# A change to a kernel

A Trainium2 kernel in Tile for eight cores. Each change is traced through the code before it is run; then its result is given, and at the end why.

## The inputs

From the reference program:

~~~python
D_MODEL = 1024
BATCH = 1
SEQ = 256
DEPTH = 1
GRID_W = 64
DA_HEADS = 4
DA_HEAD_DIM = 64
DA_V_DIM = 2 * DA_HEAD_DIM
DA_WIDTH = DA_HEADS * DA_V_DIM
Q_BLOCK = 128
ROPE_THETA = 10000.0
NA_HEADS = 8
NA_HEAD_DIM = 64
NA_WIDTH = NA_HEADS * NA_HEAD_DIM
NA_KH_MAX = 8
NA_KW = 16
N_BRANCHES = 2
IN_COLS = 3 * DA_WIDTH + 3 * NA_WIDTH + N_BRANCHES * D_MODEL
IN_SPLITS = (DA_WIDTH, 2 * DA_WIDTH, 3 * DA_WIDTH,
             3 * DA_WIDTH + NA_WIDTH, 3 * DA_WIDTH + 2 * NA_WIDTH,
             3 * DA_WIDTH + 3 * NA_WIDTH)
N_EXPERTS = 32
TOP_K = 4
D_EXPERT = 1024
SWIGLU_ALPHA = 1.702
SWIGLU_LIMIT = 7.0
MOE_BLOCK = 256
LN_EPS = 1e-5
RMS_EPS = 1e-5
DEEPNORM_ALPHA = (2 * DEPTH) ** 0.25
DEEPNORM_BETA = (8 * DEPTH) ** -0.25
kernel_name = "hybrid_diffattn_natten_moe_deepnorm"
~~~

The reference program's inputs, by name, type and shape, before any split over the cores:

~~~text
x: bfloat16 [1, 256, 1024]
w_in: bfloat16 [1, 1024, 5120]
b_in: bfloat16 [1, 5120]
lambda_q1: bfloat16 [1, 64]
lambda_k1: bfloat16 [1, 64]
lambda_q2: bfloat16 [1, 64]
lambda_k2: bfloat16 [1, 64]
subln_g: bfloat16 [1, 128]
rpb: bfloat16 [1, 8, 15, 31]
w_branch_da: bfloat16 [1, 512, 1024]
w_branch_na: bfloat16 [1, 512, 1024]
w_out: bfloat16 [1, 1024, 1024]
ln1_g: bfloat16 [1, 1024]
ln1_b: bfloat16 [1, 1024]
w_router: bfloat16 [1, 1024, 32]
b_router: bfloat16 [1, 32]
w_mlp1: bfloat16 [1, 32, 1024, 2048]
b_mlp1: bfloat16 [1, 32, 2048]
w_mlp2: bfloat16 [1, 32, 1024, 1024]
b_mlp2: bfloat16 [1, 32, 1024]
ln2_g: bfloat16 [1, 1024]
ln2_b: bfloat16 [1, 1024]
~~~

## The kernel

This version passes the check below. Parts that the changes do not touch are left out, as marked.

~~~python
import numpy as np
import concourse.bass as bass
from concourse import mybir
BF = mybir.dt.bfloat16
F32 = mybir.dt.float32
ALU = mybir.AluOpType
ACT = mybir.ActivationFunctionType
AX = mybir.AxisListType
ALL8 = ("core_a", "core_b", "hbm")
GROUPS = [list(range(8))]
ALPHA = float(2.0 ** 0.25)
LAM_INIT = 0.2
EPS = 1e-5
BIG = 512.0
def input_shard_spec():
    return {
        "rpb": (None, ALL8, None, None),
        "w_branch_da": (None, None, ALL8),
        "w_branch_na": (None, None, ALL8),
        "w_out": (None, None, ALL8),
        "w_mlp1": (None, ALL8, None, None),
        "b_mlp1": (None, ALL8, None),
        "w_mlp2": (None, ALL8, None, None),
        "b_mlp2": (None, ALL8, None),
    }
def _consts():
    import ml_dtypes
    P = 128
    ident = np.eye(P, dtype=np.float32)
# ... lines 30 to 37 left out
    pos = np.arange(256, dtype=np.float64).reshape(128, 2).T.reshape(-1)
    inv = 10000.0 ** (-np.arange(0, 64, 2, dtype=np.float64) / 64)
    ang = pos[None, :] * inv[:, None]
    cos = np.tile(np.cos(ang), (4, 1))
    sin = np.tile(np.sin(ang), (4, 1))
# ... lines 43 to 47 left out
    mask = np.concatenate([np.tile(mask[m::2].reshape(32, 32, 2).transpose(0, 2, 1).reshape(32, 64)[::-1], (4, 1)) for m in range(2)], axis=1)
    iota = np.tile(np.arange(256, dtype=np.float32)[None, :], (P, 1))
# ... lines 50 to 55 left out
    return np.concatenate(list(parts.values()), axis=1).astype(ml_dtypes.bfloat16), offs
def kernel(tc, ins, outs):
    nc = tc.nc
    out = outs[0]
    P = 128
# ... lines 61 to 67 left out
    with contextlib.ExitStack() as stack:
        cp = stack.enter_context(tc.sbuf_pool(name="cp", bufs=1))
        w1p = stack.enter_context(tc.sbuf_pool(name="w1p", bufs=18))
        w2p = stack.enter_context(tc.sbuf_pool(name="w2p", bufs=20))
        ysp = stack.enter_context(tc.sbuf_pool(name="ysp", bufs=4))
        tp = stack.enter_context(tc.sbuf_pool(name="tp", bufs=10))
        sp = stack.enter_context(tc.sbuf_pool(name="sp", bufs=2))
        psp = stack.enter_context(tc.psum_pool(name="psp", bufs=8))
        def psum(dt=F32, name="ps"):
            n = 512 if dt == F32 else 1024
            return psp.tile([P, n], dt, name=name, tag="ps")
        x_sb = cp.tile([P, 2, 1024], BF, name="x_sb", tag="tA")
        x = ins["x"]
        nc.sync.dma_start(out=x_sb[:], in_=x[0].rearrange("(p c) d -> p c d", c=2))
        const = cp.tile([P, const_np.shape[1]], BF, name="const")
        ca = offs["perm"][1]
        nc.scalar.dma_start(out=const[:, 0:ca], in_=const_dram[:, 0:ca])
        def cst(n):
            a, b = offs[n]
            return const[:, a:b]
        ident, perm, lst = cst("ident"), cst("perm"), cst("lst")
        w_in = ins["w_in"]
        wda = cp.tile([P, 8, 3, 128], BF, name="wda", tag="tB")
        wna = cp.tile([P, 8, 3, 64], BF, name="wna", tag="tE")
        wgt = cp.tile([P, 8, 2, 128], BF, name="wgt", tag="tC")
# ... lines 93 to 104 left out
        b40 = cp.tile([40, 128], BF, name="b40")
        nc.scalar.dma_start(out=b40[:], in_=b_in[0].rearrange("(h c) -> h c", c=128))
        b80 = cp.tile([80, 64], BF, name="b80")
        nc.scalar.dma_start(out=b80[:], in_=b_in[0].rearrange("(h c) -> h c", c=64))
        bv = cp.tile([P, 192], BF, name="bv")
# ... lines 110 to 113 left out
        toep = cp.tile([P, 4, 66], BF, name="toep")
# ... lines 115 to 117 left out
        lamt = cp.tile([P, 4, 64], BF, name="lamt")
        for i, n in enumerate(["lambda_q1", "lambda_q2", "lambda_k1", "lambda_k2"]):
            nc.gpsimd.dma_start(out=lamt[:, i, :], in_=bass_bcast(ins[n][0:1, :], P))
        subg = cp.tile([P, 1], BF, name="subg")
        nc.gpsimd.dma_start(out=subg[:], in_=ins["subln_g"][0, :].rearrange("(p o) -> p o", o=1))
        wbda = cp.tile([P, 4, 128], BF, name="wbda")
        nc.sync.dma_start(out=wbda[:], in_=ins["w_branch_da"][0].rearrange("(h p) c -> p h c", p=P))
        wbna = cp.tile([64, 8, 128], BF, name="wbna")
        nc.sync.dma_start(out=wbna[:], in_=ins["w_branch_na"][0].rearrange("(h p) c -> p h c", p=64))
        wo = cp.tile([P, 8, 128], BF, name="wo")
        nc.sync.dma_start(out=wo[:], in_=ins["w_out"][0].rearrange("(j p) c -> p j c", p=P))
        wr = cp.tile([P, 8, 32], BF, name="wr")
        nc.gpsimd.dma_start(out=wr[:], in_=ins["w_router"][0].rearrange("(j p) c -> p j c", p=P))
        gb = cp.tile([16, 128], BF, name="gb")
        nc.gpsimd.dma_start(out=gb[0:8, :], in_=ins["ln1_g"][0].rearrange("(j p) -> j p", p=P))
        nc.gpsimd.dma_start(out=gb[8:16, :], in_=ins["ln1_b"][0].rearrange("(j p) -> j p", p=P))
        brt = cp.tile([P, 32], BF, name="brt")
        nc.gpsimd.dma_start(out=brt[:], in_=bass_bcast(ins["b_router"][0:1, :], P))
        gbs = cp.tile([P, 2, 128], BF, name="gbs")
        for i, n in enumerate(["ln1_g", "ln1_b"]):
            nc.gpsimd.dma_start(out=gbs[:, i, :], in_=bass_bcast(ins[n][0].rearrange("(j p) -> j p", p=P)[bass.ds(pp_, 1), :], P))
        b1 = cp.tile([4, 2048], BF, name="b1")
        nc.gpsimd.dma_start(out=b1[:], in_=ins["b_mlp1"][0])
        b2 = cp.tile([4, 1024], BF, name="b2")
        nc.gpsimd.dma_start(out=b2[:], in_=ins["b_mlp2"][0])
        g2 = cp.tile([P, 2, 256], BF, name="g2")
        for i, n in enumerate(["ln2_g", "ln2_b"]):
            src = bass.AP(tensor=ins[n][0:1, 0:1].tensor, offset=0, ap=[[0, 32], [256, 4], [1, 256]])
            nc.gpsimd.dma_start(out=g2[:, i, :], in_=src)
        W1, W2 = ins["w_mlp1"], ins["w_mlp2"]
        w1t, w2t = {}, {}
        flow = []
        def stream(dst, src, size):
            d = nc.sync.dma_start(out=dst, in_=src)
            flow.append((d, size))
            back, i = size, len(flow) - 2
            while i >= 0 and back + flow[i][1] <= 6:
                back += flow[i][1]
                i -= 1
            if i >= 0:
                tc.add_manual_dep(d.ins, flow[i][0].ins.name, mybir.DependencyInfo(mybir.DependencyClass.Sync, mybir.DependencyReason.DATA), reason="bounded queue")
        for e in range(4):
            for j in range(8):
                t = w1p.tile([P, 2048], BF, name="w1t", tag="w1t")
                stream(t[:], W1[0, e, j * P:(j + 1) * P, :], 2)
                w1t[e, j] = t
            for m in range(8):
                t = w2p.tile([P, 1024], BF, name="w2t", tag="w2t")
                stream(t[:], W2[0, e, m * P:(m + 1) * P, :], 1)
                w2t[e, m] = t
        ones = cp.tile([P, 128], BF, name="ones")
        nc.vector.memset(ones[:], 1.0)
        nhalf = cp.tile([P, 2], F32, name="nhalf")
        nc.vector.memset(nhalf[:], -0.5)
        bdf = cp.tile([P, 128], F32, name="bdf")
        nc.gpsimd.tensor_copy(bdf[:], cst("bd"))
        oneh = cp.tile([4, 4, 256], BF, name="oneh")
        nc.vector.memset(oneh[:], 1.0)
        nc.vector.tensor_tensor(out=oneh[:], in0=oneh[:], in1=ident[0:4, 0:4].unsqueeze(2).to_broadcast([4, 4, 256]), op=ALU.mult)
        bias_na = cp.tile([P, 2, 256], BF, name="bias_na")
# ... lines 178 to 187 left out
        ball = cp.tile([P, 40], F32, name="ball")
        nc.vector.tensor_copy(ball[:], pbt[:, 0:40])
        ball64 = cp.tile([64, 80], F32, name="ball64")
        nc.vector.tensor_copy(ball64[:], pbt[0:64, 64:144])
        bcol = cp.tile([P, 6], F32, name="bcol")
# ... lines 193 to 199 left out
        lprod = tp.tile([P, 2, 64], F32, name="lprod", tag="t1k")
        nc.vector.tensor_tensor(out=lprod[:], in0=lamt[:, 0:2, :], in1=lamt[:, 2:4, :], op=ALU.mult)
        lsum = cp.tile([P, 2], F32, name="lsum")
        nc.vector.tensor_reduce(out=lsum[:], in_=lprod[:], axis=AX.X, op=ALU.add)
        lexp = cp.tile([P, 2], F32, name="lexp")
        nc.scalar.activation(lexp[:], lsum[:], ACT.Exp)
        neglam = cp.tile([P, 1], F32, name="neglam")
        nc.vector.scalar_tensor_tensor(out=neglam[:], in0=lexp[:, 1:2], scalar=-LAM_INIT, in1=lexp[:, 0:1], op0=ALU.add, op1=ALU.subtract)
        sg02 = cp.tile([P, 1], F32, name="sg02")
        nc.vector.tensor_scalar(out=sg02[:], in0=subg[:], scalar1=1.0 - LAM_INIT, scalar2=None, op0=ALU.mult)
        xT = cp.tile([P, 8, 256], BF, name="xT", tag="tD")
# ... lines 211 to 217 left out
        xs = cp.tile([P, 256], F32, name="xs")
# ... lines 219 to 223 left out
        qk = tp.tile([P, 2, 256], BF, name="qk", tag="t1k")
# ... lines 225 to 232 left out
        v_sb = cp.tile([P, 2, 192], BF, name="v_sb")
# ... lines 234 to 238 left out
        qn = cp.tile([64, 2, 256], BF, name="qn")
# ... lines 240 to 243 left out
        t1 = tp.tile([P, 2, 256], BF, name="t1", tag="t1k")
        nc.vector.tensor_tensor(out=t1[:], in0=qk[:], in1=cst("cos").unsqueeze(1).to_broadcast([P, 2, 256]), op=ALU.mult)
        t2 = tp.tile([P, 2, 256], BF, name="t2", tag="t1k")
        nc.vector.tensor_tensor(out=t2[:], in0=psr[:].rearrange("p (s t) -> p s t", s=2), in1=cst("sin").unsqueeze(1).to_broadcast([P, 2, 256]), op=ALU.mult)
        kr = tp.tile([P, 256], BF, name="kr", tag="t1k")
        nc.vector.tensor_tensor(out=kr[:], in0=t1[:, 1, :], in1=t2[:, 1, :], op=ALU.add)
        qr = tp.tile([P, 128], BF, name="qr", tag="t1k")
# ... lines 251 to 253 left out
        mx = cp.tile([P, 2], F32, name="mx")
        nmx = cp.tile([P, 2], F32, name="nmx")
        sums = cp.tile([P, 2], F32, name="sums")
        pp = tp.tile([P, 2, 256], BF, name="pp", tag="t1k")
# ... lines 258 to 262 left out
        rs = cp.tile([P, 2], F32, name="rs")
        nc.vector.reciprocal(rs[:], sums[:])
        rl = cp.tile([P, 1], F32, name="rl")
        nc.vector.tensor_tensor(out=rl[:], in0=rs[:, 1:2], in1=neglam[:], op=ALU.mult)
        wa = tp.tile([P, 256], BF, name="wa", tag="t1k")
        nc.vector.tensor_scalar(out=wa[:], in0=pp[:, 0, :], scalar1=rs[:, 0:1], scalar2=None, op0=ALU.mult)
        ww = tp.tile([P, 256], BF, name="ww", tag="t1k")
# ... lines 270 to 273 left out
        wT = tp.tile([P, 2, 128], BF, name="wT", tag="t1k")
# ... lines 275 to 278 left out
        sq = tp.tile([P, 128], F32, name="sq", tag="t1k")
        ssq = cp.tile([P, 1], F32, name="ssq")
        nc.scalar.activation(sq[:], pso[:, 0:128], ACT.Square, accum_out=ssq[:])
        msq = cp.tile([P, 1], F32, name="msq")
        nc.vector.tensor_scalar(out=msq[:], in0=ssq[:], scalar1=1.0 / 128, scalar2=EPS, op0=ALU.mult, op1=ALU.add)
        rr = cp.tile([P, 1], F32, name="rr")
        nc.gpsimd.tensor_tensor(out=rr[:], in0=msq[:], in1=nhalf[:, 0:1], op=ALU.pow)
        oa = tp.tile([P, 128], BF, name="oa", tag="t1k")
        nc.vector.tensor_scalar(out=oa[:], in0=pso[:, 0:128], scalar1=rr[:], scalar2=None, op0=ALU.mult)
        pat = psum(BF, "pat")
        nc.tensor.transpose(pat[:, 0:128], oa[:], ident)
        aT = cp.tile([P, 128], BF, name="aT")
        nc.vector.tensor_scalar(out=aT[:], in0=pat[:, 0:128], scalar1=sg02[:], scalar2=None, op0=ALU.mult)
        aall = cp.tile([P, 8, 128], BF, name="aall")
        with tc.collective(replica_groups=GROUPS, shared_outs=[aall[:]], sems=1) as cc:
            inc = cc.remote_dma_broadcast_einops(aall[:], aT[:], remote_sem=cc.sems[0], repeat="R p f -> S p R f")
            cc.wait_inc(cc.sems[0], inc, acquire=[aall[:]])
        ns = psum(name="ns")
        nmax = cp.tile([P, 2], F32, name="nmax")
        nneg = cp.tile([P, 2], F32, name="nneg")
        nsum = cp.tile([P, 2], F32, name="nsum")
        pn = tp.tile([P, 2, 256], BF, name="pn", tag="t1k")
# ... lines 301 to 308 left out
        nrec = cp.tile([P, 2], F32, name="nrec")
        nc.vector.reciprocal(nrec[:], nsum[:])
        pnn = tp.tile([P, 2, 256], BF, name="pnn", tag="t1k")
# ... lines 312 to 317 left out
        pT = tp.tile([P, 2, 256], BF, name="pT", tag="t1k")
        nc.vector.tensor_copy(pT[:].rearrange("p k q -> p (k q)"), pnt[:, 0:512])
        psnb = psum(name="psnb")
        for k in range(2):
            nc.tensor.matmul(psnb[0:64, 0:256], v_sb[:, k, 128:192], pT[:, k, :], start=(k == 0), stop=(k == 1))
        nbT = tp.tile([64, 256], BF, name="nbT", tag="t1k")
        nc.scalar.copy(nbT[:], psnb[0:64, 0:256])
        nball = cp.tile([64, 8, 256], BF, name="nball", tag="tA")
        with tc.collective(replica_groups=GROUPS, shared_outs=[nball[:]], sems=1) as cc:
            inc = cc.remote_dma_broadcast_einops(nball[:], nbT[:], remote_sem=cc.sems[0], repeat="R p f -> S p R f")
            cc.wait_inc(cc.sems[0], inc, acquire=[nball[:]])
        psg = psum(name="psg")
        for s in range(2):
            for j in range(8):
                nc.tensor.matmul(psg[:, s * 256:(s + 1) * 256], wgt[:, j, s, :], xT[:, j, :], start=(j == 0), stop=(j == 7))
        bgh = cp.tile([P, 2], F32, name="bgh")
        nc.vector.tensor_scalar(out=bgh[:], in0=bcol[:, 4:6], scalar1=0.5, scalar2=None, op0=ALU.mult)
        gth = cp.tile([P, 2, 256], F32, name="gth")
        for s in range(2):
# ... lines 337 to 339 left out
        gbc = cp.tile([P, 2, 8], F32, name="gbc")
        nc.vector.tensor_copy(gbc[:].rearrange("p a j -> p (a j)"), pgb[:, 0:16])
        gw = cp.tile([P, 8, 2, 32], BF, name="gw")
# ... lines 343 to 347 left out
        cgb = cp.tile([P, 2, 32], F32, name="cgb")
        nc.vector.tensor_copy(cgb[:, 0, :], pcg[:, 0:32])
        nc.vector.tensor_tensor(out=cgb[:, 1, :], in0=pcg[:, 32:64], in1=brt[:], op=ALU.add)
        gws = cp.tile([P, 32], F32, name="gws")
# ... lines 352 to 357 left out
        ma = tp.tile([P, 256], F32, name="ma", tag="t1k")
        nc.vector.scalar_tensor_tensor(out=ma[:], in0=gth[:, 0, :], scalar=1.0, in1=psy[:, 0:256], op0=ALU.add, op1=ALU.mult)
        mb_ = tp.tile([P, 256], F32, name="mb_", tag="t1k")
        nc.vector.scalar_tensor_tensor(out=mb_[:], in0=gth[:, 1, :], scalar=1.0, in1=psy[:, 256:512], op0=ALU.add, op1=ALU.mult)
        mg = tp.tile([P, 256], BF, name="mg", tag="t1k")
        nc.vector.tensor_tensor(out=mg[:], in0=ma[:], in1=mb_[:], op=ALU.add)
        mall = cp.tile([P, 8, 256], BF, name="mall", tag="tB")
        with tc.collective(replica_groups=GROUPS, shared_outs=[mall[:]], sems=1) as cc:
            inc = cc.remote_dma_broadcast_einops(mall[:], mg[:], remote_sem=cc.sems[0], repeat="R p f -> S p R f")
            cc.wait_inc(cc.sems[0], inc, acquire=[mall[:]])
        psz = psum(name="psz")
        for j in range(8):
            nc.tensor.matmul(psz[:, 0:256], wo[:, j, :], mall[:, j, :], start=(j == 0), stop=(j == 7))
        zT = tp.tile([P, 256], F32, name="zT", tag="t1k")
        nc.vector.scalar_tensor_tensor(out=zT[:], in0=psz[:, 0:256], scalar=0.5, in1=xs[:], op0=ALU.mult, op1=ALU.add)
        zTb = tp.tile([P, 256], BF, name="zTb", tag="t1k")
        nc.scalar.copy(zTb[:], zT[:])
        psl = psum(name="psl")
        for c in range(2):
            nc.tensor.matmul(psl[:, c * 32:(c + 1) * 32], zT[:, c * P:(c + 1) * P], gws[:], start=True, stop=True)
        pzt = psum(BF, "pzt")
        for c in range(2):
            nc.tensor.transpose(pzt[:, c * 128:(c + 1) * 128], zTb[:, c * P:(c + 1) * P], ident)
        zb = cp.tile([P, 2, 128], BF, name="zb")
        nc.scalar.copy(zb[:].rearrange("p c k -> p (c k)"), pzt[:, 0:256])
        stl = cp.tile([P, 2, 38], F32, name="stl")
        nc.vector.tensor_copy(stl[:, :, 0:32], psl[:, 0:64].rearrange("p (c k) -> p c k", c=2))
        for c in range(2):
            nc.vector.bn_stats(out=stl[:, c, 32:38], in_=pzt[:, c * 128:(c + 1) * 128])
        stall = cp.tile([P, 8, 76], F32, name="stall", tag="tE")
        with tc.collective(replica_groups=GROUPS, shared_outs=[stall[:]], sems=1) as cc:
            inc = cc.remote_dma_broadcast_einops(stall[:], stl[:].rearrange("p c k -> p (c k)"), remote_sem=cc.sems[0], repeat="R p f -> S p R f")
            cc.wait_inc(cc.sems[0], inc, acquire=[stall[:]])
        zall = cp.tile([P, 8, 256], BF, name="zall", tag="tA")
        with tc.collective(replica_groups=GROUPS, shared_outs=[zall[:]], sems=1) as cc:
            inc = cc.remote_dma_broadcast_einops(zall[:], zb[:].rearrange("p c k -> p (c k)"), remote_sem=cc.sems[0], repeat="R p f -> S p R f")
            cc.wait_inc(cc.sems[0], inc, acquire=[zall[:]])
        lraw = tp.tile([P, 2, 32], F32, name="lraw", tag="t1k")
        nc.vector.tensor_reduce(out=lraw[:], in_=stall[:].rearrange("p r (c k) -> p c k r", c=2)[:, :, 0:32, :], axis=AX.X, op=ALU.add)
        mv = cp.tile([P, 2, 2], F32, name="mv")
        st6 = tp.tile([P, 2, 48], F32, name="st6", tag="t1k")
        nc.vector.tensor_copy(st6[:].rearrange("p c (r k) -> p c r k", k=6), stall[:].rearrange("p r (c k) -> p c r k", c=2)[:, :, :, 32:38])
        for c in range(2):
            nc.vector.bn_aggr(out=mv[:, c, :], in_=st6[:, c, :])
        vare = cp.tile([P, 2], F32, name="vare")
        nc.vector.tensor_scalar(out=vare[:], in0=mv[:, :, 1], scalar1=EPS, scalar2=None, op0=ALU.add)
        rstd = cp.tile([P, 2], F32, name="rstd")
        nc.gpsimd.tensor_tensor(out=rstd[:], in0=vare[:], in1=nhalf[:], op=ALU.pow)
        nmu = cp.tile([P, 2], F32, name="nmu")
        nc.vector.tensor_scalar(out=nmu[:], in0=mv[:, :, 0], scalar1=-1.0, scalar2=None, op0=ALU.mult)
        lg = tp.tile([P, 2, 32], F32, name="lg", tag="t1k")
        for c in range(2):
            nc.vector.scalar_tensor_tensor(out=lg[:, c, :], in0=cgb[:, 0, :], scalar=nmu[:, c:c + 1], in1=lraw[:, c, :], op0=ALU.mult, op1=ALU.add)
        lg2 = tp.tile([P, 2, 32], F32, name="lg2", tag="t1k")
        top8 = cp.tile([P, 2, 8], F32, name="top8")
        msk = cp.tile([P, 2, 32], BF, name="msk")
# ... lines 414 to 417 left out
        mk4 = cp.tile([P, 2, 4], BF, name="mk4")
        nc.vector.tensor_copy(mk4[:], msk[:, :, bass.ds(pv_ * 4, 4)])
        nm4 = cp.tile([P, 2, 4], BF, name="nm4")
        nc.vector.tensor_scalar(out=nm4[:], in0=mk4[:], scalar1=-BIG, scalar2=BIG, op0=ALU.mult, op1=ALU.add)
        ppos = psum(name="ppos")
        nc.tensor.matmul(ppos[:, 0:8], lst, mk4[:].rearrange("p c e -> p (c e)"), start=True, stop=False)
        nc.tensor.matmul(ppos[:, 4:8], ones[:], mk4[:, 0, :], start=False, stop=False)
        nc.tensor.matmul(ppos[:, 0:8], ident, nm4[:].rearrange("p c e -> p (c e)"), start=False, stop=True)
        ntop = cp.tile([P, 2], F32, name="ntop")
        nc.vector.tensor_scalar(out=ntop[:], in0=top8[:, :, 0], scalar1=-1.0, scalar2=None, op0=ALU.mult)
        ex = tp.tile([P, 2, 32], F32, name="ex", tag="t1k")
        gu = tp.tile([P, 2, 32], F32, name="gu", tag="t1k")
        gsum = cp.tile([P, 2], F32, name="gsum")
# ... lines 431 to 433 left out
        grec = cp.tile([P, 2], F32, name="grec")
        nc.vector.reciprocal(grec[:], gsum[:])
        gt4 = cp.tile([P, 2, 4], BF, name="gt4")
        for c in range(2):
            nc.vector.tensor_scalar(out=gt4[:, c, :], in0=gu[:, c, bass.ds(pv_ * 4, 4)], scalar1=grec[:, c:c + 1], scalar2=None, op0=ALU.mult)
        xh = cp.tile([P, 2, 8, 128], BF, name="xh", tag="tC")
        for c in range(2):
            nc.vector.tensor_scalar(out=xh[:, c], in0=zall[:].rearrange("p r (c k) -> p c r k", c=2)[:, c], scalar1=nmu[:, c:c + 1], scalar2=rstd[:, c:c + 1], op0=ALU.add, op1=ALU.mult)
        xres = cp.tile([P, 2, 1024], BF, name="xres", tag="tD")
        nc.gpsimd.memset(xres[:], 0.0)
        gbsA = cp.tile([P, 2, 128], F32, name="gbsA")
        nc.vector.tensor_scalar(out=gbsA[:], in0=gbs[:], scalar1=ALPHA, scalar2=None, op0=ALU.mult)
        xsl = tp.tile([P, 2, 128], F32, name="xsl", tag="t1k")
        for c in range(2):
            nc.vector.tensor_scalar(out=xsl[:, c, :], in0=zb[:, c, :], scalar1=nmu[:, c:c + 1], scalar2=rstd[:, c:c + 1], op0=ALU.add, op1=ALU.mult)
        xs2 = tp.tile([P, 2, 128], F32, name="xs2", tag="t1k")
# ... lines 450 to 452 left out
        for c in range(2):
            nc.tensor.transpose(pg4[0:4, c * 128:(c + 1) * 128], gt4[:, c, :], ident)
        g4T = cp.tile([4, 256], BF, name="g4T")
        nc.scalar.copy(g4T[:], pg4[0:4, 0:256])
        part = cp.tile([P, 2, 1024], BF, name="part")
        def moe(C):
            nblk = 4 * C // 128
            S = cp.tile([P, 2, 4, C], BF, name="S")
            nc.vector.tensor_tensor(
                out=S[:].rearrange("p c e s -> p (c e) s"),
                in0=cst("iota")[:, 0:C].unsqueeze(1).to_broadcast([P, 8, C]),
                in1=ppos[:, 0:8].unsqueeze(2).to_broadcast([P, 8, C]),
                op=ALU.is_equal,
            )
            xg = cp.tile([P, 8, 4 * C], BF, name="xg", tag="tB")
            per = 512 // (4 * C) if 4 * C <= 512 else 1
            for j in range(8):
                for n0 in range(0, 4 * C, 512):
                    nn = min(512, 4 * C)
                    if per == 1 or j % per == 0:
                        pxg = psum(name="pxg")
                    o = (j % per) * nn
                    for c in range(2):
                        nc.tensor.matmul(pxg[:, o:o + nn], xh[:, c, j, :], S[:, c].rearrange("p e s -> p (e s)")[:, n0:n0 + nn], start=(c == 0), stop=(c == 1))
                    dst = xg[:, j, n0:n0 + nn]
                    if j % 2 == 0:
                        nc.vector.tensor_scalar(out=dst, in0=pxg[:, o:o + nn], scalar1=gbc[:, 0, j:j + 1], scalar2=gbc[:, 1, j:j + 1], op0=ALU.mult, op1=ALU.add)
                    else:
                        nc.scalar.activation(dst, pxg[:, o:o + nn], ACT.Identity, bias=gbc[:, 1, j:j + 1], scale=gbc[:, 0, j:j + 1])
            SG = cp.tile([P, 2, 4, C], BF, name="SG")
            nc.vector.tensor_tensor(
                out=SG[:].rearrange("p c e s -> p (c e) s"),
                in0=S[:].rearrange("p c e s -> p (c e) s"),
                in1=gt4[:].rearrange("p c e -> p (c e)").unsqueeze(2).to_broadcast([P, 8, C]),
                op=ALU.mult,
            )
            SGT = cp.tile([P, nblk, 256], BF, name="SGT")
            for b in range(nblk):
                psg_ = psum(BF, "psg_")
                for c in range(2):
                    nc.tensor.transpose(psg_[:, c * 128:(c + 1) * 128], SG[:, c].rearrange("p e s -> p (e s)")[:, b * 128:(b + 1) * 128], ident)
                nc.scalar.copy(SGT[:, b, :], psg_[:, 0:256])
            pouts = {}
            def out_start():
                for c in range(2):
                    for hf in range(2):
                        po = psum(name="po")
                        pouts[c, hf] = po
                        nc.tensor.matmul(po[:], ident, xres[:, c, hf * 512:(hf + 1) * 512], start=True, stop=False)
                        nc.tensor.matmul(po[:], g4T[:, c * 128:(c + 1) * 128], b2[:, hf * 512:(hf + 1) * 512], start=False, stop=False)
            def out_add(e, last):
                for hf in range(2):
                    for c in range(2):
                        nc.tensor.matmul(pouts[c, hf][:], SGT[:, e, c * 128:(c + 1) * 128], ysb[e][:, hf * 512:(hf + 1) * 512], start=False, stop=last)
            ysb = {}
            for e in range(4):
                actT = sp.tile([P, 8, C], BF, name="actT", tag="actT")
                hp = [psum(name="hp") for _ in range(4)]
                for j in range(-1, 8):
                    for m in range(8):
                        for gl in range(2):
                            o = ((m % 2) * 2 + gl) * C
                            dst = hp[m // 2][:, o:o + C]
                            if j < 0:
                                lhs = b1[:].rearrange("e (i t) -> e t i", t=2)[:, gl, m * 128:(m + 1) * 128]
                                nc.tensor.matmul(dst, lhs, oneh[:, e, 0:C], start=(m % 2 == 0 and gl == 0), stop=False)
                            else:
                                lhs = w1t[e, j][:].rearrange("p (i t) -> p t i", t=2)[:, gl, m * 128:(m + 1) * 128]
                                nc.tensor.matmul(dst, lhs, xg[:, j, e * C:(e + 1) * C], start=False, stop=(j == 7 and m % 2 == 1 and gl == 1))
                for b in range(4):
                    hv = hp[b][:].rearrange("p (m g s) -> p g m s", m=2, g=2)
                    gl = sp.tile([P, 2, C], BF, name="gl", tag="gl")
                    nc.vector.tensor_scalar(out=gl[:], in0=hv[:, 0], scalar1=7.0, scalar2=None, op0=ALU.min)
                    th = sp.tile([P, 2, C], BF, name="th", tag="th")
                    nc.scalar.activation(th[:], gl[:], ACT.Tanh, scale=0.851)
                    ln = sp.tile([P, 2, C], BF, name="ln", tag="ln")
                    nc.vector.tensor_scalar(out=ln[:], in0=hv[:, 1], scalar1=7.0, scalar2=-7.0, op0=ALU.min, op1=ALU.max)
                    tt = sp.tile([P, 2, C], BF, name="tt", tag="tt")
                    nc.vector.scalar_tensor_tensor(out=tt[:], in0=th[:], scalar=1.0, in1=gl[:], op0=ALU.add, op1=ALU.mult)
                    nc.vector.scalar_tensor_tensor(out=actT[:, 2 * b:2 * b + 2, :], in0=ln[:], scalar=1.0, in1=tt[:], op0=ALU.add, op1=ALU.mult)
                yb = [psum(name="yb") for _ in range(2)]
                for m in range(8):
                    for hf in range(2):
                        nc.tensor.matmul(yb[hf][:], actT[:, m, :], w2t[e, m][:, hf * 512:(hf + 1) * 512], start=(m == 0), stop=(m == 7))
                ysb[e] = ysp.tile([P, 1024], BF, name="ysb", tag="ysb")
                nc.scalar.mul(ysb[e][:, 0:512], yb[0][:], 0.5)
                nc.vector.tensor_scalar(out=ysb[e][:, 512:1024], in0=yb[1][:], scalar1=0.5, scalar2=None, op0=ALU.mult)
                if e == 2:
                    out_start()
                    for i in range(3):
                        out_add(i, False)
            out_add(3, True)
            for hf in range(2):
                nc.scalar.copy(part[:, 0, hf * 512:(hf + 1) * 512], pouts[0, hf][:])
                nc.vector.tensor_copy(part[:, 1, hf * 512:(hf + 1) * 512], pouts[1, hf][:])
        moe(128)
        yr = cp.tile([P, 8, 256], BF, name="yr", tag="tC")
        with tc.collective(replica_groups=GROUPS, shared_outs=[yr[:]], sems=1) as cc:
            inc = cc.remote_dma_broadcast_einops(
                yr[:], part[:], remote_sem=cc.sems[0],
                rearrange="R (S a) c (q f) -> S (a c q) R f", sizes=dict(a=16, q=4))
            cc.wait_inc(cc.sems[0], inc, acquire=[yr[:]])
        py = psum(name="py")
        for r in range(8):
            nc.tensor.matmul(py[:, 0:256], ident, yr[:, r, :], start=(r == 0), stop=(r == 7))
        stt = cp.tile([P, 2], F32, name="stt")
        sqd = tp.tile([P, 256], F32, name="sqd", tag="t1k")
# ... lines 560 to 563 left out
        mv2 = cp.tile([P, 2], F32, name="mv2")
        nc.vector.tensor_copy(mv2[:], pst[:, 0:2])
        nvar = cp.tile([P, 1], F32, name="nvar")
        nc.vector.scalar_tensor_tensor(out=nvar[:], in0=mv2[:, 0:1], scalar=mv2[:, 0:1], in1=mv2[:, 1:2], op0=ALU.mult, op1=ALU.subtract)
        ve2 = cp.tile([P, 1], F32, name="ve2")
        nc.vector.tensor_scalar(out=ve2[:], in0=nvar[:], scalar1=-1.0, scalar2=EPS, op0=ALU.mult, op1=ALU.add)
        rs2 = cp.tile([P, 1], F32, name="rs2")
        nc.gpsimd.tensor_tensor(out=rs2[:], in0=ve2[:], in1=nhalf[:, 0:1], op=ALU.pow)
        o1 = tp.tile([P, 256], F32, name="o1", tag="t1k")
        nc.vector.tensor_scalar(out=o1[:], in0=py[:, 0:256], scalar1=mv2[:, 0:1], scalar2=rs2[:], op0=ALU.subtract, op1=ALU.mult)
        o2 = tp.tile([P, 256], F32, name="o2", tag="t1k")
        nc.vector.tensor_tensor(out=o2[:], in0=o1[:], in1=g2[:, 0, :], op=ALU.mult)
        o3 = tp.tile([P, 256], BF, name="o3", tag="t1k")
        nc.vector.tensor_tensor(out=o3[:], in0=o2[:], in1=g2[:, 1, :], op=ALU.add)
        oall = cp.tile([P, 8, 256], BF, name="oall", tag="tD")
        with tc.collective(replica_groups=GROUPS, shared_outs=[oall[:]], sems=1) as cc:
            inc = cc.remote_dma_broadcast_einops(oall[:], o3[:], remote_sem=cc.sems[0], repeat="R p f -> S p R f")
            cc.wait_inc(cc.sems[0], inc, acquire=[oall[:]])
        ov = out[0].rearrange("(r t) (q f) -> (t q) r f", r=8, q=4)
        nc.sync.dma_start(out=ov, in_=oall[:])
def bass_bcast(ap, n):
    return ap.to_broadcast([n, ap.shape[1]])
~~~

## The check

Each version is built for the chip and then run in the instruction-level simulator with its race detector on. The run must end, and the outputs must be finite and agree with the reference within bounds. A version can fail by a data race, a semaphore race, a deadlock, NaN or inf, wrong values, a read of memory that it has not written, or a refusal by the build. The simulator fills memory that was never written with NaN and refuses most reads of bytes that still belong to an earlier tile. Tile gives a tile its slot at its first write; tiles of one tag take their slots in the order in which the code first writes them, while other ready work may be reordered; a deadlock over slots is found when the kernel is built.

## Change 1, to the kernel above

~~~diff
--- before.py
+++ after.py
@@ -67,9 +67,9 @@
     import contextlib
     with contextlib.ExitStack() as stack:
         cp = stack.enter_context(tc.sbuf_pool(name="cp", bufs=1))
-        w1p = stack.enter_context(tc.sbuf_pool(name="w1p", bufs=18))
-        w2p = stack.enter_context(tc.sbuf_pool(name="w2p", bufs=20))
-        ysp = stack.enter_context(tc.sbuf_pool(name="ysp", bufs=4))
+        w1p = stack.enter_context(tc.sbuf_pool(name="w1p", bufs=1))
+        w2p = stack.enter_context(tc.sbuf_pool(name="w2p", bufs=1))
+        ap_ = stack.enter_context(tc.sbuf_pool(name="ap", bufs=1))
         tp = stack.enter_context(tc.sbuf_pool(name="tp", bufs=10))
         sp = stack.enter_context(tc.sbuf_pool(name="sp", bufs=2))
         psp = stack.enter_context(tc.psum_pool(name="psp", bufs=8))
@@ -145,10 +145,25 @@
             src = bass.AP(tensor=ins[n][0:1, 0:1].tensor, offset=0, ap=[[0, 32], [256, 4], [1, 256]])
             nc.gpsimd.dma_start(out=g2[:, i, :], in_=src)
         W1, W2 = ins["w_mlp1"], ins["w_mlp2"]
-        w1t, w2t = {}, {}
+        NW1, NW2 = 19, 16
+        w1b = [w1p.tile([P, 2048], BF, name=f"w1b{i}") for i in range(NW1)]
+        w2b = [w2p.tile([P, 1024], BF, name=f"w2b{i}") for i in range(NW2)]
+        order = []
+        for e in range(4):
+            order += [(1, e, j) for j in range(8)] + [(2, e, m) for m in range(8)]
+        early = sum(1 for k, e, j in order if e < 2) + NW1 - 16
+        def w1t(e, j):
+            return w1b[(e * 8 + j) % NW1]
+        def w2t(e, m):
+            return w2b[(e * 8 + m) % NW2]
+        def load(k, e, j):
+            if k == 1:
+                return nc.sync.dma_start(out=w1t(e, j)[:], in_=W1[0, e, j * P:(j + 1) * P, :])
+            return nc.sync.dma_start(out=w2t(e, j)[:], in_=W2[0, e, j * P:(j + 1) * P, :])
         flow = []
-        def stream(dst, src, size):
-            d = nc.sync.dma_start(out=dst, in_=src)
+        for k, e, j in order[:early]:
+            d = load(k, e, j)
+            size = 2 if k == 1 else 1
             flow.append((d, size))
             back, i = size, len(flow) - 2
             while i >= 0 and back + flow[i][1] <= 6:
@@ -156,15 +171,6 @@
                 i -= 1
             if i >= 0:
                 tc.add_manual_dep(d.ins, flow[i][0].ins.name, mybir.DependencyInfo(mybir.DependencyClass.Sync, mybir.DependencyReason.DATA), reason="bounded queue")
-        for e in range(4):
-            for j in range(8):
-                t = w1p.tile([P, 2048], BF, name="w1t", tag="w1t")
-                stream(t[:], W1[0, e, j * P:(j + 1) * P, :], 2)
-                w1t[e, j] = t
-            for m in range(8):
-                t = w2p.tile([P, 1024], BF, name="w2t", tag="w2t")
-                stream(t[:], W2[0, e, m * P:(m + 1) * P, :], 1)
-                w2t[e, m] = t
         ones = cp.tile([P, 128], BF, name="ones")
         nc.vector.memset(ones[:], 1.0)
         nhalf = cp.tile([P, 2], F32, name="nhalf")
@@ -290,9 +296,6 @@
         aT = cp.tile([P, 128], BF, name="aT")
         nc.vector.tensor_scalar(out=aT[:], in0=pat[:, 0:128], scalar1=sg02[:], scalar2=None, op0=ALU.mult)
         aall = cp.tile([P, 8, 128], BF, name="aall")
-        with tc.collective(replica_groups=GROUPS, shared_outs=[aall[:]], sems=1) as cc:
-            inc = cc.remote_dma_broadcast_einops(aall[:], aT[:], remote_sem=cc.sems[0], repeat="R p f -> S p R f")
-            cc.wait_inc(cc.sems[0], inc, acquire=[aall[:]])
         ns = psum(name="ns")
         nmax = cp.tile([P, 2], F32, name="nmax")
         nneg = cp.tile([P, 2], F32, name="nneg")
@@ -323,9 +326,11 @@
         nbT = tp.tile([64, 256], BF, name="nbT", tag="t1k")
         nc.scalar.copy(nbT[:], psnb[0:64, 0:256])
         nball = cp.tile([64, 8, 256], BF, name="nball", tag="tA")
-        with tc.collective(replica_groups=GROUPS, shared_outs=[nball[:]], sems=1) as cc:
-            inc = cc.remote_dma_broadcast_einops(nball[:], nbT[:], remote_sem=cc.sems[0], repeat="R p f -> S p R f")
-            cc.wait_inc(cc.sems[0], inc, acquire=[nball[:]])
+        with tc.collective(replica_groups=GROUPS, shared_outs=[aall[:], nball[:]], sems=2) as cc:
+            inc1 = cc.remote_dma_broadcast_einops(aall[:], aT[:], remote_sem=cc.sems[0], repeat="R p f -> S p R f")
+            inc2 = cc.remote_dma_broadcast_einops(nball[:], nbT[:], remote_sem=cc.sems[1], repeat="R p f -> S p R f")
+            cc.wait_inc(cc.sems[0], inc1, acquire=[aall[:]])
+            cc.wait_inc(cc.sems[1], inc2, acquire=[nball[:]])
         psg = psum(name="psg")
         for s in range(2):
             for j in range(8):
@@ -378,25 +383,24 @@
         pzt = psum(BF, "pzt")
         for c in range(2):
             nc.tensor.transpose(pzt[:, c * 128:(c + 1) * 128], zTb[:, c * P:(c + 1) * P], ident)
-        zb = cp.tile([P, 2, 128], BF, name="zb")
-        nc.scalar.copy(zb[:].rearrange("p c k -> p (c k)"), pzt[:, 0:256])
-        stl = cp.tile([P, 2, 38], F32, name="stl")
+        msgc = cp.tile([P, 204], F32, name="msgc")
+        zb = msgc[:, 0:128].bitcast(BF).rearrange("p (c k) -> p c k", c=2)
+        stl = msgc[:, 128:204].rearrange("p (c k) -> p c k", c=2)
+        nc.scalar.copy(msgc[:, 0:128].bitcast(BF), pzt[:, 0:256])
         nc.vector.tensor_copy(stl[:, :, 0:32], psl[:, 0:64].rearrange("p (c k) -> p c k", c=2))
         for c in range(2):
             nc.vector.bn_stats(out=stl[:, c, 32:38], in_=pzt[:, c * 128:(c + 1) * 128])
-        stall = cp.tile([P, 8, 76], F32, name="stall", tag="tE")
-        with tc.collective(replica_groups=GROUPS, shared_outs=[stall[:]], sems=1) as cc:
-            inc = cc.remote_dma_broadcast_einops(stall[:], stl[:].rearrange("p c k -> p (c k)"), remote_sem=cc.sems[0], repeat="R p f -> S p R f")
-            cc.wait_inc(cc.sems[0], inc, acquire=[stall[:]])
-        zall = cp.tile([P, 8, 256], BF, name="zall", tag="tA")
-        with tc.collective(replica_groups=GROUPS, shared_outs=[zall[:]], sems=1) as cc:
-            inc = cc.remote_dma_broadcast_einops(zall[:], zb[:].rearrange("p c k -> p (c k)"), remote_sem=cc.sems[0], repeat="R p f -> S p R f")
-            cc.wait_inc(cc.sems[0], inc, acquire=[zall[:]])
+        call = cp.tile([P, 8, 204], F32, name="call", tag="tA")
+        with tc.collective(replica_groups=GROUPS, shared_outs=[call[:]], sems=1) as cc:
+            inc = cc.remote_dma_broadcast_einops(call[:], msgc[:], remote_sem=cc.sems[0], repeat="R p f -> S p R f")
+            cc.wait_inc(cc.sems[0], inc, acquire=[call[:]])
+        zall = call[:].bitcast(BF)[:, :, 0:256]
+        stall = call[:, :, 128:204]
         lraw = tp.tile([P, 2, 32], F32, name="lraw", tag="t1k")
-        nc.vector.tensor_reduce(out=lraw[:], in_=stall[:].rearrange("p r (c k) -> p c k r", c=2)[:, :, 0:32, :], axis=AX.X, op=ALU.add)
+        nc.vector.tensor_reduce(out=lraw[:], in_=stall.rearrange("p r (c k) -> p c k r", c=2)[:, :, 0:32, :], axis=AX.X, op=ALU.add)
         mv = cp.tile([P, 2, 2], F32, name="mv")
         st6 = tp.tile([P, 2, 48], F32, name="st6", tag="t1k")
-        nc.vector.tensor_copy(st6[:].rearrange("p c (r k) -> p c r k", k=6), stall[:].rearrange("p r (c k) -> p c r k", c=2)[:, :, :, 32:38])
+        nc.vector.tensor_copy(st6[:].rearrange("p c (r k) -> p c r k", k=6), stall.rearrange("p r (c k) -> p c r k", c=2)[:, :, :, 32:38])
         for c in range(2):
             nc.vector.bn_aggr(out=mv[:, c, :], in_=st6[:, c, :])
         vare = cp.tile([P, 2], F32, name="vare")
@@ -422,7 +426,16 @@
         ppos = psum(name="ppos")
         nc.tensor.matmul(ppos[:, 0:8], lst, mk4[:].rearrange("p c e -> p (c e)"), start=True, stop=False)
         nc.tensor.matmul(ppos[:, 4:8], ones[:], mk4[:, 0, :], start=False, stop=False)
+        for c in range(2):
+            nc.tensor.matmul(ppos[:, 8:12], ones[:], mk4[:, c, :], start=False, stop=False)
         nc.tensor.matmul(ppos[:, 0:8], ident, nm4[:].rearrange("p c e -> p (c e)"), start=False, stop=True)
+        cnt = cp.tile([P, 2], F32, name="cnt")
+        nc.vector.tensor_reduce(out=cnt[0:1, 0:1], in_=ppos[0:1, 8:12], axis=AX.X, op=ALU.max)
+        nc.vector.tensor_scalar(out=cnt[0:1, 1:2], in0=cnt[0:1, 0:1], scalar1=64.5, scalar2=None, op0=ALU.is_gt)
+        flag = cp.tile([1, 1], mybir.dt.int32, name="flag")
+        nc.vector.scalar_tensor_tensor(out=flag[:], in0=cnt[0:1, 0:1], scalar=128.5, in1=cnt[0:1, 1:2], op0=ALU.is_gt, op1=ALU.add)
+        pos = cp.tile([P, 8], F32, name="pos")
+        nc.vector.tensor_copy(pos[:], ppos[:, 0:8])
         ntop = cp.tile([P, 2], F32, name="ntop")
         nc.vector.tensor_scalar(out=ntop[:], in0=top8[:, :, 0], scalar1=-1.0, scalar2=None, op0=ALU.mult)
         ex = tp.tile([P, 2, 32], F32, name="ex", tag="t1k")
@@ -438,7 +451,7 @@
             nc.vector.tensor_scalar(out=gt4[:, c, :], in0=gu[:, c, bass.ds(pv_ * 4, 4)], scalar1=grec[:, c:c + 1], scalar2=None, op0=ALU.mult)
         xh = cp.tile([P, 2, 8, 128], BF, name="xh", tag="tC")
         for c in range(2):
-            nc.vector.tensor_scalar(out=xh[:, c], in0=zall[:].rearrange("p r (c k) -> p c r k", c=2)[:, c], scalar1=nmu[:, c:c + 1], scalar2=rstd[:, c:c + 1], op0=ALU.add, op1=ALU.mult)
+            nc.vector.tensor_scalar(out=xh[:, c], in0=zall.rearrange("p r (c k) -> p c r k", c=2)[:, c], scalar1=nmu[:, c:c + 1], scalar2=rstd[:, c:c + 1], op0=ALU.add, op1=ALU.mult)
         xres = cp.tile([P, 2, 1024], BF, name="xres", tag="tD")
         nc.gpsimd.memset(xres[:], 0.0)
         gbsA = cp.tile([P, 2, 128], F32, name="gbsA")
@@ -455,97 +468,151 @@
         g4T = cp.tile([4, 256], BF, name="g4T")
         nc.scalar.copy(g4T[:], pg4[0:4, 0:256])
         part = cp.tile([P, 2, 1024], BF, name="part")
-        def moe(C):
+        def moe(C, base):
             nblk = 4 * C // 128
-            S = cp.tile([P, 2, 4, C], BF, name="S")
+            per = 128 // C
+            held = {}
+            todo = list(order)
+            for l in todo[:early]:
+                held[l[0], (l[1] * 8 + l[2]) % (NW1 if l[0] == 1 else NW2)] = l
+                if base:
+                    load(*l)
+            todo = todo[early:]
+            done = set()
+            def refill(k, e):
+                done.update((k, e, j) for j in range(8))
+                while todo:
+                    l = todo[0]
+                    slot = l[0], (l[1] * 8 + l[2]) % (NW1 if l[0] == 1 else NW2)
+                    if held[slot] not in done:
+                        return
+                    held[slot] = l
+                    load(*todo.pop(0))
+            S = ap_.tile([P, 2, 4, C], BF, name="S", tag="S")
+            if base:
+                pb = cp.tile([P, 8], F32, name="pb")
+                nc.vector.tensor_scalar(out=pb[:], in0=pos[:], scalar1=-float(base), scalar2=None, op0=ALU.add)
+            else:
+                pb = pos
             nc.vector.tensor_tensor(
                 out=S[:].rearrange("p c e s -> p (c e) s"),
                 in0=cst("iota")[:, 0:C].unsqueeze(1).to_broadcast([P, 8, C]),
-                in1=ppos[:, 0:8].unsqueeze(2).to_broadcast([P, 8, C]),
+                in1=pb[:].unsqueeze(2).to_broadcast([P, 8, C]),
                 op=ALU.is_equal,
             )
             xg = cp.tile([P, 8, 4 * C], BF, name="xg", tag="tB")
-            per = 512 // (4 * C) if 4 * C <= 512 else 1
+            jb = 512 // (4 * C)
             for j in range(8):
-                for n0 in range(0, 4 * C, 512):
-                    nn = min(512, 4 * C)
-                    if per == 1 or j % per == 0:
-                        pxg = psum(name="pxg")
-                    o = (j % per) * nn
+                if j % jb == 0:
+                    pxg = psum(name="pxg")
+                o = (j % jb) * 4 * C
+                for c in range(2):
+                    nc.tensor.matmul(pxg[:, o:o + 4 * C], xh[:, c, j, :], S[:, c].rearrange("p e s -> p (e s)"), start=(c == 0), stop=(c == 1))
+                dst = xg[:, j, :]
+                if j % 2 == 0:
+                    nc.vector.tensor_scalar(out=dst, in0=pxg[:, o:o + 4 * C], scalar1=gbc[:, 0, j:j + 1], scalar2=gbc[:, 1, j:j + 1], op0=ALU.mult, op1=ALU.add)
+                else:
+                    nc.scalar.activation(dst, pxg[:, o:o + 4 * C], ACT.Identity, bias=gbc[:, 1, j:j + 1], scale=gbc[:, 0, j:j + 1])
+            SG = ap_.tile([P, 2, 4, C], BF, name="SG", tag="SG")
+            SGT = ap_.tile([P, nblk, 256], BF, name="SGT", tag="SGT")
+            def gated():
+                nc.vector.tensor_tensor(
+                    out=SG[:].rearrange("p c e s -> p (c e) s"),
+                    in0=S[:].rearrange("p c e s -> p (c e) s"),
+                    in1=gt4[:].rearrange("p c e -> p (c e)").unsqueeze(2).to_broadcast([P, 8, C]),
+                    op=ALU.mult,
+                )
+                for b in range(nblk):
+                    psg_ = psum(BF, "psg_")
                     for c in range(2):
-                        nc.tensor.matmul(pxg[:, o:o + nn], xh[:, c, j, :], S[:, c].rearrange("p e s -> p (e s)")[:, n0:n0 + nn], start=(c == 0), stop=(c == 1))
-                    dst = xg[:, j, n0:n0 + nn]
-                    if j % 2 == 0:
-                        nc.vector.tensor_scalar(out=dst, in0=pxg[:, o:o + nn], scalar1=gbc[:, 0, j:j + 1], scalar2=gbc[:, 1, j:j + 1], op0=ALU.mult, op1=ALU.add)
-                    else:
-                        nc.scalar.activation(dst, pxg[:, o:o + nn], ACT.Identity, bias=gbc[:, 1, j:j + 1], scale=gbc[:, 0, j:j + 1])
-            SG = cp.tile([P, 2, 4, C], BF, name="SG")
-            nc.vector.tensor_tensor(
-                out=SG[:].rearrange("p c e s -> p (c e) s"),
-                in0=S[:].rearrange("p c e s -> p (c e) s"),
-                in1=gt4[:].rearrange("p c e -> p (c e)").unsqueeze(2).to_broadcast([P, 8, C]),
-                op=ALU.mult,
-            )
-            SGT = cp.tile([P, nblk, 256], BF, name="SGT")
-            for b in range(nblk):
-                psg_ = psum(BF, "psg_")
-                for c in range(2):
-                    nc.tensor.transpose(psg_[:, c * 128:(c + 1) * 128], SG[:, c].rearrange("p e s -> p (e s)")[:, b * 128:(b + 1) * 128], ident)
-                nc.scalar.copy(SGT[:, b, :], psg_[:, 0:256])
+                        nc.tensor.transpose(psg_[:, c * 128:(c + 1) * 128], SG[:, c].rearrange("p e s -> p (e s)")[:, b * 128:(b + 1) * 128], ident)
+                    nc.scalar.copy(SGT[:, b, :], psg_[:, 0:256])
             pouts = {}
             def out_start():
-                for c in range(2):
-                    for hf in range(2):
+                for hf in range(2):
+                    for c in range(2):
                         po = psum(name="po")
                         pouts[c, hf] = po
-                        nc.tensor.matmul(po[:], ident, xres[:, c, hf * 512:(hf + 1) * 512], start=True, stop=False)
-                        nc.tensor.matmul(po[:], g4T[:, c * 128:(c + 1) * 128], b2[:, hf * 512:(hf + 1) * 512], start=False, stop=False)
-            def out_add(e, last):
+                        src = part if base else xres
+                        nc.tensor.matmul(po[:], ident, src[:, c, hf * 512:(hf + 1) * 512], start=True, stop=False)
+                        if not base:
+                            nc.tensor.matmul(po[:], g4T[:, c * 128:(c + 1) * 128], b2[:, hf * 512:(hf + 1) * 512], start=False, stop=False)
+            def out_add(blk, last):
                 for hf in range(2):
                     for c in range(2):
-                        nc.tensor.matmul(pouts[c, hf][:], SGT[:, e, c * 128:(c + 1) * 128], ysb[e][:, hf * 512:(hf + 1) * 512], start=False, stop=last)
-            ysb = {}
-            for e in range(4):
-                actT = sp.tile([P, 8, C], BF, name="actT", tag="actT")
-                hp = [psum(name="hp") for _ in range(4)]
+                        nc.tensor.matmul(pouts[c, hf][:], SGT[:, blk, c * 128:(c + 1) * 128], ysb[:, blk, hf * 512:(hf + 1) * 512], start=False, stop=last)
+            ysb = ap_.tile([P, nblk, 1024], BF, name="ysb", tag="ysb")
+            mb = 512 // (2 * C)
+            nb = 8 // mb
+            actT = {}
+            def mlp1(e):
+                actT[e] = sp.tile([P, 8, C], BF, name="actT", tag="actT")
+                hp = [psum(name="hp") for _ in range(nb)]
                 for j in range(-1, 8):
                     for m in range(8):
                         for gl in range(2):
-                            o = ((m % 2) * 2 + gl) * C
-                            dst = hp[m // 2][:, o:o + C]
+                            o = ((m % mb) * 2 + gl) * C
+                            dst = hp[m // mb][:, o:o + C]
                             if j < 0:
                                 lhs = b1[:].rearrange("e (i t) -> e t i", t=2)[:, gl, m * 128:(m + 1) * 128]
-                                nc.tensor.matmul(dst, lhs, oneh[:, e, 0:C], start=(m % 2 == 0 and gl == 0), stop=False)
+                                nc.tensor.matmul(dst, lhs, oneh[:, e, 0:C], start=(m % mb == 0 and gl == 0), stop=False)
                             else:
-                                lhs = w1t[e, j][:].rearrange("p (i t) -> p t i", t=2)[:, gl, m * 128:(m + 1) * 128]
-                                nc.tensor.matmul(dst, lhs, xg[:, j, e * C:(e + 1) * C], start=False, stop=(j == 7 and m % 2 == 1 and gl == 1))
-                for b in range(4):
-                    hv = hp[b][:].rearrange("p (m g s) -> p g m s", m=2, g=2)
-                    gl = sp.tile([P, 2, C], BF, name="gl", tag="gl")
+                                lhs = w1t(e, j)[:].rearrange("p (i t) -> p t i", t=2)[:, gl, m * 128:(m + 1) * 128]
+                                nc.tensor.matmul(dst, lhs, xg[:, j, e * C:(e + 1) * C], start=False, stop=(j == 7 and m % mb == mb - 1 and gl == 1))
+                refill(1, e)
+                for b in range(nb):
+                    hv = hp[b][:].rearrange("p (m g s) -> p g m s", m=mb, g=2)
+                    gl = sp.tile([P, mb, C], BF, name="gl", tag="gl")
                     nc.vector.tensor_scalar(out=gl[:], in0=hv[:, 0], scalar1=7.0, scalar2=None, op0=ALU.min)
-                    th = sp.tile([P, 2, C], BF, name="th", tag="th")
+                    th = sp.tile([P, mb, C], BF, name="th", tag="th")
                     nc.scalar.activation(th[:], gl[:], ACT.Tanh, scale=0.851)
-                    ln = sp.tile([P, 2, C], BF, name="ln", tag="ln")
+                    ln = sp.tile([P, mb, C], BF, name="ln", tag="ln")
                     nc.vector.tensor_scalar(out=ln[:], in0=hv[:, 1], scalar1=7.0, scalar2=-7.0, op0=ALU.min, op1=ALU.max)
-                    tt = sp.tile([P, 2, C], BF, name="tt", tag="tt")
+                    tt = sp.tile([P, mb, C], BF, name="tt", tag="tt")
                     nc.vector.scalar_tensor_tensor(out=tt[:], in0=th[:], scalar=1.0, in1=gl[:], op0=ALU.add, op1=ALU.mult)
-                    nc.vector.scalar_tensor_tensor(out=actT[:, 2 * b:2 * b + 2, :], in0=ln[:], scalar=1.0, in1=tt[:], op0=ALU.add, op1=ALU.mult)
+                    nc.vector.scalar_tensor_tensor(out=actT[e][:, mb * b:mb * (b + 1), :], in0=ln[:], scalar=1.0, in1=tt[:], op0=ALU.add, op1=ALU.mult)
+            def mlp2(e):
+                p0, blk = (e % per) * C, e // per
                 yb = [psum(name="yb") for _ in range(2)]
                 for m in range(8):
                     for hf in range(2):
-                        nc.tensor.matmul(yb[hf][:], actT[:, m, :], w2t[e, m][:, hf * 512:(hf + 1) * 512], start=(m == 0), stop=(m == 7))
-                ysb[e] = ysp.tile([P, 1024], BF, name="ysb", tag="ysb")
-                nc.scalar.mul(ysb[e][:, 0:512], yb[0][:], 0.5)
-                nc.vector.tensor_scalar(out=ysb[e][:, 512:1024], in0=yb[1][:], scalar1=0.5, scalar2=None, op0=ALU.mult)
-                if e == 2:
-                    out_start()
-                    for i in range(3):
-                        out_add(i, False)
-            out_add(3, True)
+                        nc.tensor.matmul(yb[hf][p0:p0 + C, :], actT[e][:, m, :], w2t(e, m)[:, hf * 512:(hf + 1) * 512], start=(m == 0), stop=(m == 7))
+                refill(2, e)
+                nc.scalar.mul(ysb[p0:p0 + C, blk, 0:512], yb[0][p0:p0 + C, :], 0.5)
+                nc.vector.tensor_scalar(out=ysb[p0:p0 + C, blk, 512:1024], in0=yb[1][p0:p0 + C, :], scalar1=0.5, scalar2=None, op0=ALU.mult)
+            mlp1(0)
+            gated()
+            mlp1(1)
+            mlp2(0)
+            mlp1(2)
+            mlp2(1)
+            out_start()
+            if C == 64:
+                out_add(0, False)
+                mlp1(3)
+                mlp2(2)
+                mlp2(3)
+                out_add(1, True)
+            else:
+                out_add(0, False)
+                out_add(1, False)
+                mlp2(2)
+                out_add(2, False)
+                mlp1(3)
+                mlp2(3)
+                out_add(3, True)
             for hf in range(2):
                 nc.scalar.copy(part[:, 0, hf * 512:(hf + 1) * 512], pouts[0, hf][:])
                 nc.vector.tensor_copy(part[:, 1, hf * 512:(hf + 1) * 512], pouts[1, hf][:])
-        moe(128)
+        which = nc.values_load(flag[0:1, 0:1], min_val=0, max_val=2)
+        for arm in tc.Switch(which, 3):
+            if arm == 0:
+                moe(64, 0)
+            elif arm == 1:
+                moe(128, 0)
+            else:
+                moe(128, 0)
+                moe(128, 128)
         yr = cp.tile([P, 8, 256], BF, name="yr", tag="tC")
         with tc.collective(replica_groups=GROUPS, shared_outs=[yr[:]], sems=1) as cc:
             inc = cc.remote_dma_broadcast_einops(
~~~

### Trace

1. Hunks in diff order.
 - Pools: `w1p` and `w2p` go to `bufs=1`; `ysp` goes; `ap_` comes.
 - Weights: 19 tiles `w1b{i}` and 16 tiles `w2b{i}`, each written more than once. `early` loads are issued here, the others by `refill` inside `moe`.
 - The `aall` collective moves down and joins the `nball` one, `sems=2`.
 - `zb` and `stl` become views of `msgc` [128, 204] F32; `zall` and `stall` become views of `call`, tag tA.
 - `ppos` gains columns 8:12; `cnt`, `flag` and `pos` are new.
 - `moe(C, base)`: S, SG, SGT, ysb in `ap_`; `mlp1`/`mlp2` split; partition offset `p0`; new order.
 - `tc.Switch` with three arms on `flag`.

2. Space. Weights were 18·4096 + 20·2048 = 114688 bytes per partition and become 19·4096 + 16·2048 = 110592. S, SG, SGT and ysb at C=128 take 2048·3 + 8192 = 14336, what S, SG, SGT in `cp` plus `ysp` took. Tag tA grows from 4096 to 8·204·4 = 6528. tE keeps 3072 for `wna`. The total falls slightly, so space is not the failure.

3. Does the early set collide? `early` = 32 + 19 − 16 = 35: all 16 w1 and 16 w2 tiles of experts 0 and 1, then (1,2,0), (1,2,1), (1,2,2) at indices 16, 17, 18. w1 fills slots 0..18 and w2 slots 0..15, each once. The throttle loop over `flow` is unchanged in form.

4. Can `refill` overwrite a tile with readers still to be written in the code?
 - After `mlp1(0)`: the first in `todo` is (1,2,3), index 19, slot 0, held (1,0,0), done. Loads go on to (1,2,7), slot 4. Then (2,2,0), slot 0, meets (2,0,0), not done; return.
 - After `mlp1(1)`: still blocked.
 - After `mlp2(0)`: (2,2,0..7) load to slots 0..7; (1,3,0) is index 24, slot 5, held (1,0,5), done; (1,3,3) is slot 8, held (1,1,0), done; (1,3,7) is slot 12. (2,3,0), slot 8, meets (2,1,0); return.
 - After `mlp2(1)`: (2,3,0..7) load to slots 8..15.
 
 `mlp1(2)` reads slots 16, 17, 18, 0..4, all written earlier in the code; `mlp1(3)` reads 5..12; `mlp2(2)` and `mlp2(3)` read 0..7 and 8..15. Every load stands after the matmuls that read the old contents, so Tile has a write-after-read edge and the next matmul a read-after-write edge. In arm 2 the second call reloads all 35 after the first call's last read. No stale weight is found.

5. Removed wait: `wait_inc` for `aall` ran earlier. The new block waits on `sems[0]` with `inc1` and `sems[1]` with `inc2`, one increment source per semaphore, so no wait is met by the other's broadcast. `aT` keeps its own slot in `cp`. The reader of `aall` lies in left-out lines (352 to 357 by the name `psy`), after the merged block on that reading; it cannot be checked.

6. Message views. `msgc[:, 0:128].bitcast(BF)` is 256 BF columns, written by ScalarE from `pzt[:, 0:256]`. `stl` is 76 columns as (2, 38): 0:32 by the copy, 32:38 by `bn_stats`. All 204 columns are written before the broadcast. `call` bitcast is 408 BF per row; `[:, :, 0:256]` is the first 512 bytes, and `call[:, :, 128:204]` starts at byte 512. Both match. `zb[:, c, :]` later works on the view. `call` takes tA after `nball`, whose reads come earlier. The race question is left to the collective's own handshake, as for the `zall` it replaces.

7. `ppos`. The first matmul has `start=True` over 0:8 and clears the bits of the whole bank, as the Trainium skill's PSUM page says. In columns 8:12 the c=0 matmul therefore overwrites and c=1 adds, giving the total per expert. Later matmuls on 0:8 add. `cnt` takes the maximum; `flag` is (max > 128.5) + (max > 64.5): 0, 1 or 2. Its int32 output goes to SBUF; one PSUM input only in the reduce. `pos` copies 0:8, so `ppos` can be freed before the arms.

8. Does each arm cover its tokens? Flag 0 means at most 64 per expert, positions 0..63 against iota 0..63. Flag 1: 0..127. Flag 2: base 128 uses `pos` − 128; the unselected sit at 512 or above, so 384 or above, no match. The first pass gives stray positions ≥ 128 no match. `src = part if base else xres` adds the first pass once, and the `b2` term is skipped for base.

9. C=64 arithmetic. `jb` = 2: `pxg` holds j even at 0:256 and j odd at 256:512; the second `start` clears bits, not data, and j even's group has ended. VectorE reads one half and ScalarE the other; Tile's bank tracking serializes them. `mb` = 4, `nb` = 2: offsets run 0, 64, …, 448; `start` falls at m=0 and m=4 only, so other columns overwrite on their bias matmul. `hv` with m=4, g=2 has s=64, matching `gl` [P, 4, 64].

10. `p0`: for e=1, `p0` = 64, block 0. The matmul writes partitions 64:128 with M=64; the Trainium skill's TensorE page places output start partitions at 0/32/64/96, so it is legal. ScalarE and VectorE read and write 64:128. SGT block b holds experts 2b, 2b+1 at 64 rows each, the same order as `ysb`. All 128 rows of `ysb[:, 0]` are written by `mlp2(0)` and `mlp2(1)` before `out_add(0)`; block 1 before `out_add(1)`. No unwritten row is read.

11. Slots over 8 banks. C=64 tail: 4 `po` + 2 `hp` + 2 `yb` = 8; the next `yb` needs `hp`, freed by VectorE reads that depend on nothing later. C=128 tail: 4 `po` + 4 `hp` = 8; `mlp2(3)` needs `hp` freed by the VectorE reads. `actT` with two buffers: `mlp1(2)` needs actT0, freed by `mlp2(0)`, already issued; at C=64, `mlp1(3)` needs actT1, freed by `mlp2(1)`. No cycle.

12. Switch. Cores may take different arms, but no collective stands inside, so none waits for a peer there. `part` is first written inside an arm, and every arm writes all of it (c = 0, 1, hf = 0, 1). `xg`, S and `ysb` are written anew in each arm. How the builder merges slots over arms is not shown.

13. Weighing. Every new read has a writer earlier in code order, loads follow their slot's last reader, and counts agree. The riskiest new access is the refill of a persistent weight tile, closed by `if held[slot] not in done: return`. The residual risk is the builder's handling of tiles across `tc.Switch`. The forecast is a pass.

Verdict before the run: it passes the check (chance of passing: 76 in 100).

### Result

The version passed the check.

## Why change 1 passed

A near version produced NaN or inf:

~~~text
concourse.bass_interp.WorkerFailure: Worker process crashed during simulation: 1 (exit code 1), 2 (exit code 1), 3 (exit code 1), 4 (exit code 1), 5 (exit code 1), 6 (exit code 1), 7 (exit code 1), 8 (exit code 1)
Worker 1 raised bass_rust.NonfiniteError: msgc_565 has 32 nan elements, 0.061274509803921566%
(The other workers' errors are in this exception's `raised`, and on stderr.)
~~~

From that version to this one (the hunks that bear on the fault; 4 others are left out):

~~~diff
--- before.py
+++ after.py
@@ -384,17 +384,17 @@
         for c in range(2):
             nc.tensor.transpose(pzt[:, c * 128:(c + 1) * 128], zTb[:, c * P:(c + 1) * P], ident)
-        msgc = cp.tile([P, 408], BF, name="msgc")
-        zb = msgc[:, 0:256].rearrange("p (c k) -> p c k", c=2)
-        stl = msgc[:, 256:408].bitcast(F32).rearrange("p (c k) -> p c k", c=2)
-        nc.scalar.copy(msgc[:, 0:256], pzt[:, 0:256])
+        msgc = cp.tile([P, 204], F32, name="msgc")
+        zb = msgc[:, 0:128].bitcast(BF).rearrange("p (c k) -> p c k", c=2)
+        stl = msgc[:, 128:204].rearrange("p (c k) -> p c k", c=2)
+        nc.scalar.copy(msgc[:, 0:128].bitcast(BF), pzt[:, 0:256])
         nc.vector.tensor_copy(stl[:, :, 0:32], psl[:, 0:64].rearrange("p (c k) -> p c k", c=2))
         for c in range(2):
             nc.vector.bn_stats(out=stl[:, c, 32:38], in_=pzt[:, c * 128:(c + 1) * 128])
-        call = cp.tile([P, 8, 408], BF, name="call", tag="tA")
+        call = cp.tile([P, 8, 204], F32, name="call", tag="tA")
         with tc.collective(replica_groups=GROUPS, shared_outs=[call[:]], sems=1) as cc:
             inc = cc.remote_dma_broadcast_einops(call[:], msgc[:], remote_sem=cc.sems[0], repeat="R p f -> S p R f")
             cc.wait_inc(cc.sems[0], inc, acquire=[call[:]])
-        zall = call[:, :, 0:256]
-        stall = call[:].bitcast(F32)[:, :, 128:204]
+        zall = call[:].bitcast(BF)[:, :, 0:256]
+        stall = call[:, :, 128:204]
         lraw = tp.tile([P, 2, 32], F32, name="lraw", tag="t1k")
         nc.vector.tensor_reduce(out=lraw[:], in_=stall.rearrange("p r (c k) -> p c k r", c=2)[:, :, 0:32, :], axis=AX.X, op=ALU.add)
~~~

The easiest place to break was the combined message. `msgc` carries two dtypes: 256 bf16 values in bytes 0 to 511 and 76 fp32 statistics in bytes 512 to 815, and the message shows the checker testing the tile for finite values.

The near version declared `msgc = cp.tile([P, 408], BF, name="msgc")`. Its message counts 32 NaN at 0.0612745%, and 32 / (128·408 = 52224) is exactly that; over 128·204 fp32 elements it would be 0.1225%. So the tile was tested as bf16. The message does not name columns; likely they are low halves of fp32 words in `stl`. Those are mantissa bits, and one pattern in 256 has the eight exponent bits all set: 128·76 = 9728 words predict about 38.

`msgc = cp.tile([P, 204], F32, name="msgc")` prevents this. A statistic is tested as the fp32 it is. A word of two bf16 values takes its exponent from the upper one, so it is finite whenever that bf16 is. Byte positions are equal in both versions, and `call` changes dtype likewise. The rule comes from the message and the declared dtype. On a chip the near layout's bits would be harmless data (not run).

The trace in hindsight. Step 4 closed the refill order and step 6 the message's offsets, which recount correctly: 408 bf16 columns, byte 512. Step 6 never asked which dtype a finiteness test uses, so the forecast of a pass was reached without weighing the risk that broke the near version.

Step 5 is false: "The new block waits on `sems[0]` with `inc1`". `cc.wait_inc` by default executes nothing; it declares the count, and later accesses of `aall` or `nball` on this core wait for it. The conclusion survives.

Step 5's reader of `aall` and step 6's reads of `nball` rested on left-out lines, and step 8's positions on `lst` in `_consts`. The pass settles step 12's doubt about tiles across `tc.Switch` for the arms that ran.

To carry over. When a change packs two dtypes into one tile through `bitcast` and sends it whole as declared, as `msgc[:]` is here, check which dtype the tile is declared with: fp32 words in a tile declared and sent as bf16 can show NaN halves to the simulator's finiteness test, while finite bf16 pairs in a tile declared and sent as fp32 cannot.
